# A change to a kernel

A Trainium2 kernel in raw Bass. Each change is traced through the code before it is run; then its result is given, and at the end why.

## The inputs

From the reference program:

~~~python
D_MODEL = 1024
BATCH = 1
SEQ = 512
DEPTH = 1
GRID_W = 64
CTX_LEN = 256
DA_HEADS = 4
DA_HEAD_DIM = 64
DA_V_DIM = 2 * DA_HEAD_DIM
DA_WIDTH = DA_HEADS * DA_V_DIM
HG_HEADS = 4
HG_HEAD_DIM = 128
HG_WIDTH = HG_HEADS * HG_HEAD_DIM
MIX_WIDTH = DA_WIDTH + HG_WIDTH
IN_WIDTH = 3 * DA_WIDTH + 5 * HG_WIDTH
SPLITS = (DA_WIDTH, 2 * DA_WIDTH, 3 * DA_WIDTH, 3 * DA_WIDTH + HG_WIDTH,
          3 * DA_WIDTH + 2 * HG_WIDTH, 3 * DA_WIDTH + 3 * HG_WIDTH, 3 * DA_WIDTH + 4 * HG_WIDTH)
CTX_KV_END = 3 * DA_WIDTH + 3 * HG_WIDTH
CTX_SPLITS = (DA_WIDTH, 2 * DA_WIDTH, 2 * DA_WIDTH + HG_WIDTH, 2 * DA_WIDTH + 2 * HG_WIDTH)
CHUNK = 64
Q_BLOCK = 128
N_EXPERTS = 16
CAPACITY_FACTOR = 2
EXPERT_FF = 1024
ROPE_THETA = 10000.0
NORM_EPS = 1e-6
N_MIXERS = 3
N_LAYERS_A = len(range(0, DEPTH, N_MIXERS))
N_LAYERS_B = len(range(1, DEPTH, N_MIXERS))
N_LAYERS_C = len(range(2, DEPTH, N_MIXERS))
RMS_EPS = 1e-6
D_FF = 4 * D_MODEL
CONV_W = 4
GDN_DK = 128
GDN_DV = 128
def setup_inputs(seed=0):
    out = dict(first_inputs(seed))
    for name, value in second_inputs(seed + 1).items():
        if name != "x":
            out[name + "_2"] = value
    return out
def setup_inputs(seed=0):
    import zlib
    import numpy as np
    out = dict(_drawn_inputs(seed))
    spreads = {}
    factors = {'norm_post_ffn': 3.047,
     'norm_mix_g_2': 3.326,
     'norm_mlp_g_2': 11.962,
     'gdn_o_norm_g_2': 18.12,
     'final_norm_g_2': 7.689}
    for name, (base, spread) in spreads.items():
        noise = np.random.default_rng([zlib.crc32(name.encode()), seed]).standard_normal(out[name].shape)
        drawn = base * np.exp(spread * noise) if base else spread * noise
        out[name] = jnp.asarray(drawn.astype(out[name].dtype))
    for name, factor in factors.items():
        out[name] = (out[name] * factor).astype(out[name].dtype)
    return out
~~~

## The kernel

This version passes the check below. Parts that the changes do not touch are left out, as marked.

~~~python
import math
import numpy as np
import concourse.bass as bass
import concourse.mybir as mybir
F32 = mybir.dt.float32
F32R = mybir.dt.float32r
U8 = mybir.dt.uint8
ALU = mybir.AluOpType
ACT = mybir.ActivationFunctionType
BF16 = mybir.dt.bfloat16
FLOOR = -32768.0
AX = mybir.AxisListType
P = 128
D = 1024
KD = D // P
T = 512
TC = 256
TT = T // P
# ... lines 19 to 21 left out
COLS = 512
# ... lines 23 to 34 left out
KB = 1024
# ... lines 36 to 39 left out
S_ADA, S_IN, S_REST, S_OUT, S_EXP, S_GIN, S_GOUT, S_MLP, S_END = 0, 4, 12, 20, 22, 118, 126, 128, 144
# ... lines 41 to 52 left out
    after = (i[:, None] > i[None, :]).astype(np.float32)
# ... lines 54 to 69 left out
    both = (up + low)[:half, :-1, :half]
# ... lines 71 to 78 left out
def allocate(nc):
# ... lines 80 to 88 left out
    m.after = m.table[:, 3 * P:4 * P]
# ... lines 90 to 109 left out
    m.gate1 = place("gate1", [P, D], at)
# ... lines 111 to 126 left out
    m.bank = nc.alloc_psum_tensor("bank", [P, 8, COLS], F32)
    return m
def slab_source(I, s):
# ... lines 130 to 137 left out
    if s < S_EXP:
        return cut(I["w_out"][0], s - S_OUT)
    if s < S_GIN:
        name, e, r = EXPERT_SLABS[s - S_EXP]
        w = I[{"g": "w_gate", "u": "w_up", "d": "w_down"}[name]]
        return w[0, e, r * COLS:(r + 1) * COLS, :].rearrange("(p k) n -> p k n", p=P)
    if s < S_GOUT:
        return cut(I["gdn_w_in_2"][0], s - S_GIN)
    if s < S_MLP:
# ... lines 147 to 153 stand in the diff
    if S_IN <= s < S_OUT:
        return s % 2
    if S_EXP <= s < S_GIN:
        n = s - S_EXP
        return ONCE if n == SLOTS else EXPERT_SLOTS[(n - (n > SLOTS)) % SLOTS]
# ... lines 159 to 163 left out
def stream(eng, m, I, first, last, freed=None):
    for s in range(first, last):
        if freed is not None and slab_before(s) is not None:
            eng.wait_ge(*freed(slab_before(s)))
        eng.dma_start(slab_tile(m, s), slab_source(I, s)).then_inc(m.slab_loaded[slot_of(s)], 16)
# ... lines 169 to 176 left out
def shaped(part, by_rows):
    return part[:, :].rearrange("p (k n) -> p k n", n=COLS if by_rows else P)
def product3(pe, out, a, b, start, stop):
    for i, (x, y) in enumerate(((a[0], b[0]), (a[0], b[1]), (a[1], b[0]))):
        mm = pe.matmul(out, x, y, start=(start and i == 0), stop=(stop and i == 2))
# ... lines 182 to 189 left out
def modulation(nc, m, I):
# ... lines 191 to 195 left out
    xn = m.xn1
# ... lines 197 to 200 left out
    bank = m.bank
# ... lines 202 to 219 left out
    with nc.Block() as block:
        @block.sync
        def _(sp):
# ... lines 223 to 233 left out
            stream(sp, m, I, 0, 4)
# ... lines 235 to 237 left out
            stream(sp, m, I, S_IN + 1, S_IN + 2, lambda s: (ada_done, s + 1))
# ... lines 239 to 244 left out
        def _(pe):
            def turn(k):
                if k >= 2:
                    pe.wait_ge(lat_out, k - 1)
                    pe.wait_ge(ctx_out, k - 1)
                b = 4 + 2 * (k % 2)
                for t in range(AT):
                    if k == 0:
                        pe.wait_ge(xn_ready, t + 1)
                    o = bank[:, b + 1, t * P:(t + 1) * P] if t < CT else bank[:, b, (t - CT) * P:(t - CT + 1) * P]
                    mm = pe.transpose(o, xn[:, t, k * P:(k + 1) * P], m.ident)
                mm.then_inc(turned, 1)
# ... lines 257 to 261 left out
            for s in range(S_IN):
# ... lines 263 to 266 left out
                if s == 1:
                    for k in range(4):
                        turn(k)
                if s == 2:
                    for k in range(4, KD):
                        turn(k)
# ... lines 273 to 292 left out
        def _(dve):
# ... lines 294 to 304 left out
            for t in range(AT):
                dve.tensor_scalar(xn[:, t, :], x[:, t, :], rstd[:, t:t + 1], None, ALU.mult).then_inc(xn_ready, 1)
# ... lines 307 to 318 left out
def project_in(nc, m, I):
    bank = m.bank
# ... lines 321 to 325 left out
    quarters = []
# ... lines 327 to 550 left out
def attention(nc, m, I):
    bank, q, k, v, out = m.bank, m.proj["qT"], m.proj["kT"], m.proj["v"], m.mix_da
    SCALE = HD ** -0.5
    units = [(h, t) for h in range(HEADS) for t in range(TT)]
    N = len(units)
# ... lines 556 to 559 left out
    st = m.arena("softmax_stats", [P, 5, N, 2], 119)
# ... lines 561 to 577 left out
    with nc.Block() as block:
# ... lines 579 to 582 left out
        def _(pe):
            def turn(w):
                pe.wait_ge(diff_ready, w + 1)
                if w:
                    pe.wait_ge(diffT_ready, 2 * w)
                if w >= 2:
                    pe.wait_ge(pv_out, w - 1)
                for i, (b, first, count) in enumerate(HALVES):
                    for j in range(count):
                        mm = pe.transpose(bank[:, b, j * P:(j + 1) * P], a[:, w % 2, (first + j) * P:(first + j + 1) * P], m.ident)
                    mm.then_inc(turned, 1)
# ... lines 594 to 675 left out
def recurrence(nc, m, I):
    bank, q, hv = m.bank, m.proj["hqT"], m.proj["hv"]
    z = (m.proj["zf"], m.proj["zb"])
    kl, qr, S = m.kl, m.qr, m.states
# ... lines 680 to 695 left out
    orders = ([0, 1, 2, 3, 4], [1, 0, 5, 4, 3])
# ... lines 697 to 723 left out
    with nc.Block() as block:
# ... lines 725 to 871 left out
        def _(act):
# ... lines 873 to 888 left out
                    act.wait_ge(total_ready[d], 4)
                    act.wait_ge(q_side[d], 4)
                act.activation(kT[d][:, c, :], bank[:, 2 + g % 4, :], ACT.Copy).then_inc(kT_ready, 1)
            act.wait_ge(read_out, cross)
# ... lines 893 to 899 stand in the diff
        m.sem(f"{tag}_{s}") for s in ("ready", "squared", "rooted", "inverse", "gated", "added")]
    n.summed = m.sem(f"{tag}_summed")
    n.squared2, n.rooted2, n.inverse2, n.scaled, n.scaled_act, n.turned = [
# ... lines 903 to 908 stand in the diff
            return (x[:, t, :].rearrange("p (r q j) -> p r q j", r=2, j=4)[:, i],
                    xn[:, t, :].rearrange("p (r j q) -> p r q j", r=2, j=4)[:, i])
        return x[:, t, cols], xn[:, t, cols]
    def cols(i):
# ... lines 913 to 919 stand in the diff
    def act_second(act, t):
        act.wait_ge(n.added, t + 1)
        act.activation(xn[:, t, :], x[:, t, :], ACT.Square, accum_out=st[:, 5, t:t + 1]).then_inc(n.squared2, 1)
        act.wait_ge(n.squared2, t + 1)
        act.activation(st[:, 6, t:t + 1], st[:, 5, t:t + 1], ACT.Sqrt, bias=m.eps[:, :], scale=1.0 / D).then_inc(n.rooted2, 1)
        if weight is None:
            src, dst = part(t, 1)
            act.wait_ge(n.inverse2, t + 1)
            act.activation(dst, src, ACT.Copy, scale=st[:, 7, t:t + 1]).then_inc(n.scaled_act, 1)
    def dve_gate(dve, t):
        for i in range(2):
            dve.wait_ge(n.squared, 2 * t + i + 1)
            if i:
                dve.tensor_tensor(st[:, 2, t:t + 1], st[:, 0, t:t + 1], st[:, 1, t:t + 1], ALU.add).then_inc(n.summed, 1)
            dve.tensor_tensor(gated(t)[:, cols(i)], bank[:, 2 * t + i, :], gate[:, cols(i)], ALU.mult).then_inc(n.gated, 1)
    def dve_add(dve, t):
        if gate is None:
            dve.wait_ge(n.ready, 2 * t + 2)
            dve.tensor_tensor(x[:, t, :], x[:, t, :], total(t), ALU.add).then_inc(n.added, 1)
            return
        dve.wait_ge(n.rooted, t + 1)
        dve.reciprocal(st[:, 4, t:t + 1], st[:, 3, t:t + 1]).then_inc(n.inverse, 1)
        dve.wait_ge(n.inverse, t + 1)
        dve.wait_ge(n.gated, 2 * t + 2)
        dve.scalar_tensor_tensor(out=x[:, t, :], in0=gated(t), scalar=st[:, 4, t:t + 1], in1=x[:, t, :],
                                 op0=ALU.mult, op1=ALU.add).then_inc(n.added, 1)
    def dve_second(dve, t):
        dve.wait_ge(n.rooted2, t + 1)
        dve.reciprocal(st[:, 7, t:t + 1], st[:, 6, t:t + 1]).then_inc(n.inverse2, 1)
        dve.wait_ge(n.inverse2, t + 1)
        if weight is None:
            src, dst = part(t, 0)
            dve.tensor_scalar(dst, src, st[:, 7, t:t + 1], None, ALU.mult).then_inc(n.scaled, 1)
        else:
            dve.scalar_tensor_tensor(out=xn[:, t, :], in0=x[:, t, :], scalar=st[:, 7, t:t + 1], in1=weight[:, :],
                                     op0=ALU.mult, op1=ALU.mult).then_inc(n.scaled, 1)
    def turn(pe, t):
        pe.wait_ge(n.scaled, t + 1)
        if weight is None:
            pe.wait_ge(n.scaled_act, t + 1)
        for k in range(KD):
            mm = pe.transpose(bank[:, 2 * t + k // 4, (k % 4) * P:(k % 4 + 1) * P], xn[:, t, k * P:(k + 1) * P], m.ident)
            if k % 4 == 3:
                mm.then_inc(n.turned, 1)
    n.act_first, n.act_second, n.dve_gate, n.dve_add, n.dve_second, n.turn = act_first, act_second, dve_gate, dve_add, dve_second, turn
    return n
def split_steps(m, tag, turned, parts):
    bank = m.bank
# ... lines 968 to 982 left out
    return n
AHEAD = 4
def ahead_product(pe, m, u, w, h, cols):
    for k in range(KD):
# ... lines 987 to 992 stand in the diff
    sel = m.cos.rearrange("p (g n) -> p g n", g=4)
    sel_ready, gates_ready, gates_out, cols_ready, quarter_in = [
        m.sem(f"rest_{n}") for n in ("sel_ready", "gates", "gates_out", "cols", "quarter_in")]
    mod_ready, a2_ready = m.sem("rest_mod"), m.sem("a2_ready")
# ... lines 997 to 999 left out
    o_ready, squared, summed, rooted, inverse, gated_out, da_scaled = [
        m.sem(f"mix_{n}") for n in ("o_ready", "squared", "summed", "rooted", "inverse", "gated", "da_scaled")]
# ... lines 1002 to 1007 left out
    w_hi_out, w_lo_out = m.sem("out_w_hi_ready"), m.sem("out_w_lo_ready")
    mix_turned, mix_hi, mix_lo = m.sem("mix_turned"), m.sem("mixT_hi_ready"), m.sem("mixT_lo_ready")
# ... lines 1010 to 1012 left out
    m.x_kept = m.sem("x2_kept")
    m.w_router = m.arena("w_router", [P, KD, 32], 117)
    fold = m.arena("fold_groups", [P, EXPERTS], 102.5)
    partial = m.arena("logit_parts", [P, 2, P], 103)
# ... lines 1017 to 1023 stand in the diff
    def weight(half, g):
        return m.ring[:, (S_OUT + half) % RING, 4 * g:4 * g + 4, :]
    def weight_lo(half):
        return w_lo[:, half]
    def turned_half(t, i):
        return bank[:, turn_bank[t] + i, :].rearrange("p (k n) -> p k n", n=P)
    with nc.Block() as block:
        @block.sync
        def _(sp):
            sp.dma_start(m.vecs[:, V_PREFFN:V_PREFFN + KD].rearrange("p (r j) -> p r j", r=2),
                         I["norm_pre_ffn"][0, :].rearrange("(r p j) -> p r j", r=2, j=4)).then_inc(quarter_in, 16)
            sp.dma_start(m.x[:, :, :], I["x"][0].rearrange("(t p) d -> p t d", p=P)).then_inc(x_in, 16)
            sp.wait_ge(zeroed, 1)
            for r in range(2):
                sp.dma_start(m.w_router[:, 4 * r:4 * r + 4, 0:EXPERTS],
# ... lines 1039 to 1052 stand in the diff
        @block.tensor
        def _(pe):
            def turn_mix(t):
                pe.wait_ge(gated_out, t + 1)
                for k in range(KD):
                    src = da[:, t, k * P:(k + 1) * P] if k < HEADS else hg[:, t, (k - HEADS) * P:(k - HEADS + 1) * P]
                    mm = pe.transpose(turned_half(t, k // 4)[:, k % 4, :], src, m.ident)
                    if k % 4 == 3:
                        mm.then_inc(mix_turned, 1)
# ... lines 1062 to 1065 left out
            def product_hi(t, half):
                out = bank[:, 2 * t + half, :]
                cols = slice(t * P, (t + 1) * P)
                pe.wait_ge(mix_hi, 2 * t + 2)
                pe.wait_ge(w_hi_out, 2 * half + 2)
                for k in range(KD):
                    pe.matmul(out, m.mixT[:, k, cols], w_hi[:, half, k, :], start=(k == 0), stop=False)
                pe.wait_ge(mix_lo, 2 * t + 2)
                for k in range(KD):
                    pe.matmul(out, a_lo[:, t % 2, k, :], w_hi[:, half, k, :], start=False, stop=False)
            def product_lo(t, half):
                out = bank[:, 2 * t + half, :]
                cols = slice(t * P, (t + 1) * P)
                pe.wait_ge(w_lo_out, 2 * half + 2)
                for k in range(KD):
                    mm = pe.matmul(out, m.mixT[:, k, cols], weight_lo(half)[:, k, :], start=False, stop=(k == KD - 1))
                mm.then_inc(n.ready, 1)
            def logits(t):
                pe.wait_ge(h_act, t + 1)
                pe.wait_ge(h_dve, t + 1)
                if t == 0:
                    pe.wait_ge(m.router_in, 32)
                for k in range(KD):
                    g = 32 * (k % 4)
                    mm = pe.matmul(bank[g:g + 32, 1, t * P:(t + 1) * P], m.w_router[:, k, :], m.h2T[:, k, t * P:(t + 1) * P],
                                   start=(k < 4), stop=(k >= 4), skip_group_check=True)
                mm.then_inc(parts_ready, 1)
            def folded(t):
                pe.wait_ge(parts_out, t + 1)
                if t == 0:
                    pe.wait_ge(fold_ready, 1)
                pe.matmul(bank[:, 0, t * EXPERTS:(t + 1) * EXPERTS], partial[:, t % 2, :], fold[:, :], start=True, stop=True)
# ... lines 1098 to 1106 left out
            turn_mix(0)
# ... lines 1108 to 1110 left out
            product_hi(0, 0)
            product_hi(0, 1)
            turn_mix(1)
            product_lo(0, 0)
            pe.wait_ge(gates_out, 1)
            gates(1)
            product_lo(0, 1)
            pe.wait_ge(gates_out, 2)
            for b in range(2):
                for j in range(4):
                    mm = pe.transpose(bank[:, 6 + b, j * P:(j + 1) * P],
# ... lines 1122 to 1144 stand in the diff
                if g == 0:
                    slab_wait(act, m, S_OUT + half)
                act.activation(w_hi[:, half, 4 * g:4 * g + 4, :], weight(half, g), ACT.Copy,
                               scale=m.mix_w[:, 4 * g:4 * g + 1]).then_inc(w_hi_out, 1)
# ... lines 1149 to 1168 left out
            def square(c):
                act.wait_ge(o_ready, c + 1)
                if c >= 2:
                    act.wait_ge(summed, c - 1)
                act.activation(sq[:, c % 2, :], bank[:, c, :], ACT.Square).then_inc(squared, 1)
            def root(c):
                act.wait_ge(summed, c + 1)
# ... lines 1176 to 1190 left out
            gate_rows(0, m.gate1[:, :])
# ... lines 1192 to 1205 left out
        def _(dve):
            def rest(half, g):
                dve.wait_ge(w_hi_out, 2 * half + g + 1)
                dve.scalar_tensor_tensor(out=weight_lo(half)[:, 4 * g:4 * g + 4, :], in0=weight(half, g), scalar=m.mix_w[:, 4 * g:4 * g + 1],
                                         in1=w_hi[:, half, 4 * g:4 * g + 4, :], op0=ALU.mult, op1=ALU.subtract).then_inc(w_lo_out, 1)
            def mix_rest(t):
                for i in range(2):
                    dve.wait_ge(mix_hi, 2 * t + i + 1)
                    dve.tensor_tensor(a_lo[:, t % 2, 4 * i:4 * i + 4, :], turned_half(t, i), m.mixT[:, 4 * i:4 * i + 4, t * P:(t + 1) * P],
                                      ALU.subtract).then_inc(mix_lo, 1)
# ... lines 1216 to 1228 left out
            def total_squares(c):
                dve.wait_ge(squared, c + 1)
                dve.tensor_reduce(ss[:, c, :], heads(sq[:, c % 2, :]), AX.X, ALU.add).then_inc(summed, 1)
# ... lines 1232 to 1259 left out
            for t in range(TT):
                if t and t + 1 < TT:
                    mix_rest(t + 1)
                if t == 1:
                    dve.wait_ge(cols_ready, 1)
                    for b in range(2):
                        g = 2 - 2 * b
                        cols = bank[:, 6 + b, :].rearrange("p (j g r) -> p g j r", j=4, r=32)[:, g:g + 2, :, 0]
                        dve.tensor_copy(m.mod[:, 16 + 8 * b:24 + 8 * b, 0].rearrange("p (g j) -> p g j", j=4), cols).then_inc(mod_ready, 1)
                    dve.wait_ge(mod_ready, 2)
# ... lines 1270 to 1280 left out
def route(nc, m, I):
    bank = m.bank
    E = EXPERTS
    lg = m.arena("logits", [P, TT, E], 81)
    ex = m.arena("logit_exp", [P, TT, E], 81.5)
    aff = m.aff
    st = m.arena("router_stats", [P, 3, TT], 82.5)
# ... lines 1288 to 1297 left out
    place_turned = m.sem("place_turned")
    logit_less = m.sem("logit_less_max")
    m.mix_norm_in = m.sem("mix_norm_in")
    with nc.Block() as block:
# ... lines 1302 to 1308 stand in the diff
        def _(pe):
            pe.wait_ge(aff_ready, 1)
            for t in range(TT):
                mm = pe.transpose(bank[0:E, 1, t * P:(t + 1) * P], aff[:, t, :], m.ident)
# ... lines 1313 to 1322 left out
        def _(dve):
# ... lines 1324 to 1326 left out
            link(dve.tensor_reduce(st[:, 0, :], raw, AX.X, ALU.max))
            dve.tensor_tensor(lg[:, :, :], raw, st[:, 0, :].unsqueeze(2).to_broadcast([P, TT, E]), ALU.subtract).then_inc(logit_less, 1)
            dve.wait_ge(expd, 1)
            link(dve.tensor_reduce(st[:, 1, :], ex[:, :, :], AX.X, ALU.add))
            link(dve.reciprocal(st[:, 2, :], st[:, 1, :]))
            dve.tensor_tensor(aff[:, :, :], ex[:, :, :], st[:, 2, :].unsqueeze(2).to_broadcast([P, TT, E]), ALU.mult).then_inc(aff_ready, 1)
# ... lines 1333 to 1342 left out
def output_norms(m, done):
    bank, x, xn = m.bank, m.x, m.xn3
    last = EXPERTS // 2 - 1
    st = m.arena("out2_stats", [P, 8, TT], 110)
    unused = m.arena("root_of_eps", [P, 1], 104)
    weight = m.table[:, 4 * P:4 * P + 2 * T]
# ... lines 1349 to 1353 left out
    n = norm_steps(m, "out2", x, xn, st, m.gate2, lambda t: m.moe[:, t, :], weight)
# ... lines 1355 to 1376 left out
    def sync(sp):
        for t in range(TT):
            sp.wait_ge(n.added, t + 1)
            sp.dma_start(m.x_spill[:, t, :], x[:, t, :]).then_inc(m.spilled, 16)
    def tensor(pe):
        for t in range(TT):
# ... lines 1383 to 1385 left out
            for half in range(2):
                cols = slice(half * COLS, (half + 1) * COLS)
                for part in range(2):
                    pe.wait_ge(done[part], 2 * EXPERTS)
                    mm = pe.matmul(bank[:, 2 * t + half, :], m.spread[:, last % 2, t * P:(t + 1) * P],
                                   m.y[part][:, cols], start=False, stop=(part == 1))
                mm.then_inc(n.ready, 1)
# ... lines 1393 to 1396 left out
        n.turn(pe, 0)
        n.turn(pe, 1)
        start(0)
        n.turn(pe, 2)
        start(1)
        start(2)
        n.turn(pe, 3)
# ... lines 1404 to 1446 left out
def experts(nc, m, I):
    bank = m.bank
# ... lines 1449 to 1457 left out
    spread_ready = m.sem("spread_ready")
# ... lines 1459 to 1461 left out
    g_half, u_half, y_half = m.sem("expert_gate_half"), m.sem("expert_up_half"), m.sem("expert_down_half")
    g_ready = m.sem("expert_gate")
    u_ready = m.sem("expert_up")
# ... lines 1465 to 1471 left out
    y_lo = m.sem("expert_out_lo_ready")
    spread_out = m.sem("pair_spread_out")
    summed = m.sem("expert_sum_added")
    at = {slab: S_EXP + n for n, slab in enumerate(EXPERT_SLABS)}
    NS = 2 * TT
    tail = output_norms(m, (y_hi, y_lo))
    X_AFTER = max(s for s in range(S_EXP, S_GIN) if slot_of(s) == 7)
    def used(s):
        name, e, r = EXPERT_SLABS[s - S_EXP]
        return {"g": (g_half, g_ready), "u": (u_half, u_ready), "d": (y_half, y_ready)}[name][r], e + 1
    with nc.Block() as block:
        @block.sync
        def _(sp):
            stream(sp, m, I, S_EXP + SLOTS + 1, S_GIN + 2, used)
            sp.wait_ge(*used(X_AFTER))
            sp.dma_start(m.x[:, :, :], m.x_spill[:, :, :]).then_inc(m.x_back, 16)
            stream(sp, m, I, S_GIN + 2, S_GIN + RING, used)
            tail.sync(sp)
        @block.tensor
        def _(pe):
            def gather(i):
                pe.wait_ge(onehot_ready, i + 1)
                if i >= 2:
                    pe.wait_ge(summed, NS * (i - 1))
                for k in range(KD):
                    for t in range(TT):
                        mm = pe.matmul(bank[:, k // 4, (k % 4) * P:(k % 4 + 1) * P], m.xn2[:, t, k * P:(k + 1) * P],
                                       m.onehot[:, t, :], start=(t == 0), stop=(t == TT - 1))
                mm.then_inc(gathered, 1)
                for t in range(TT):
                    pe.transpose(bank[:, 2, t * P:(t + 1) * P], m.onehot[:, t, :], m.ident)
                for t in range(TT):
# ... lines 1504 to 1510 stand in the diff
                    for k in range(4):
                        for half in range(2):
# ... lines 1513 to 1519 stand in the diff
                    mm = pe.transpose(bank[:, 6, c * P:(c + 1) * P], hid[:, c * P:(c + 1) * P], m.ident)
                mm.then_inc(hid_turned, 1)
            def down_product(e):
                pe.wait_ge(hidT_ready, e + 1)
                if e:
                    pe.wait_ge(y_lo, 2 * e)
                for r in range(2):
                    s = at["d", e, r]
                    slab_wait(pe, m, s)
                    for k in range(4):
                        for half in range(2):
                            mm = pe.matmul(bank[half * H:(half + 1) * H, 7, :], hidT[:, k, r * H:(r + 1) * H],
# ... lines 1532 to 1548 stand in the diff
                    if e % 2 == 0:
                        pe.wait_ge(xin_a, e // 2 + 1)
                        pe.wait_ge(xin_v, e // 2 + 1)
                        pe.wait_ge(spread_ready, e // 2 + 1)
# ... lines 1553 to 1568 stand in the diff
                    down_product(e - 1)
            tail.sums(pe, 1)
            tail.tensor(pe)
        @block.scalar
        def _(act):
            def take_in(i):
# ... lines 1575 to 1580 left out
                if i >= 2:
                    act.wait_ge(spread_out, NS * (i - 1))
                act.activation(m.spread[:, i % 2, :], bank[:, 2, :], ACT.Copy).then_inc(spread_ready, 1)
# ... lines 1584 to 1588 left out
            for e in range(EXPERTS + 1):
                if e < EXPERTS:
                    act.wait_ge(g_ready, e + 1)
# ... lines 1592 to 1601 left out
                if e:
                    i, r = divmod(e - 1, 2)
                    act.wait_ge(y_ready, e)
                    if i and r == 0:
                        act.wait_ge(spread_out, NS * i)
# ... lines 1607 to 1611 left out
        def _(dve):
# ... lines 1613 to 1627 left out
            def add_pair(i):
                for q in range(NS):
                    t, n = divmod(q, 2)
                    dst = m.moe[:, t, n * COLS:(n + 1) * COLS]
                    dve.wait_ge(spread_out, NS * i + q + 1)
                    if i:
                        dve.wait_ge(summed, NS * (i - 1) + q + 1)
                        dve.tensor_tensor(dst, dst, bank[:, q % 2, :], ALU.add).then_inc(summed, 1)
                    else:
                        dve.tensor_copy(dst, bank[:, q % 2, :]).then_inc(summed, 1)
            mark(0)
            take_in(0)
            for e in range(EXPERTS + 1):
                if e < EXPERTS:
# ... lines 1642 to 1647 left out
                    dve.wait_ge(u_ready, e + 1)
# ... lines 1649 to 1657 left out
                if e:
                    i, r = divmod(e - 1, 2)
                    for half in range(2):
                        dst = slice(r * H, (r + 1) * H), slice(half * COLS, (half + 1) * COLS)
                        dve.wait_ge(y_hi, 2 * (e - 1) + half + 1)
                        dve.tensor_tensor(m.y[1][dst], bank[half * H:(half + 1) * H, 7, :], m.y[0][dst], ALU.subtract).then_inc(y_lo, 1)
            tail.vector(dve)
def gdn_project(nc, m, I):
    bank = m.bank
# ... lines 1667 to 1683 left out
    zeroed, fold_ready, parts_ready, parts_out, folded, rates_out = [
        m.sem(f"rates_{n}") for n in ("zeroed", "fold", "parts", "parts_out", "folded", "out")]
# ... lines 1686 to 1690 left out
    with nc.Block() as block:
        @block.sync
        def _(sp):
# ... lines 1694 to 1697 left out
            stream(sp, m, I, S_GIN + RING, S_GIN + RING + 1)
# ... lines 1699 to 1701 left out
        def _(pe):
# ... lines 1703 to 1713 left out
            for q in range(AHEAD, QKV):
# ... lines 1715 to 1723 left out
                if q == AHEAD:
# ... lines 1725 to 1729 left out
                    mm.then_inc(folded, 1)
# ... lines 1731 to 1787 left out
        def _(act):
# ... lines 1789 to 1797 left out
            for u in range(QKV):
# ... lines 1799 to 1803 left out
                if u == AHEAD:
                    act.wait_ge(folded, 1)
# ... lines 1806 to 1821 left out
            for n in range(2):
                for t in range(TT):
# ... lines 1824 to 1827 left out
                    act.activation(m.gate[:, t, n * COLS:(n + 1) * COLS], bank[:, 4 * n + t, :], ACT.Copy).then_inc(gate_out, 1)
# ... lines 1829 to 1834 left out
def gdn_pairs(nc, m, I):
    bank = m.bank
# ... lines 1837 to 1864 left out
    squared, k_out, v_out, summed, rooted = [m.sem(f"gdn_{n}") for n in ("squared", "k_out", "v_out", "sums", "rooted")]
# ... lines 1866 to 1886 left out
    with nc.Block() as block:
# ... lines 1888 to 1900 left out
        def _(pe):
            def turn(n):
                kind, h = flat[n]
                if n >= 2:
                    prior = flat[n - 2][0]
                    if prior in (K, Q):
                        pe.wait_ge(squared, count((K, Q), n - 1))
                    if prior == K:
                        pe.wait_ge(k_out, count((K,), n - 1))
                    if prior == V:
                        pe.wait_ge(v_out, count((V,), n - 1))
                    if prior == G:
                        pe.wait_ge(g_exp, 1)
                if kind == G:
                    for t in range(TT):
                        for i, tri in enumerate((m.upto, m.after, m.ones[:, :])):
                            at = (3 * t + i) * GH
                            mm = pe.matmul(bank[:, 6 + n % 2, at:at + GH], tri, m.g[:, t, :], start=True, stop=True)
                    mm.then_inc(g_sums, 1)
                    return
                for t in range(TT):
                    mm = pe.transpose(unit_bank(n)[:, t, :], m.qkvT[:, first_row[kind] + h, t * P:(t + 1) * P], m.ident)
                mm.then_inc(turned, 1)
# ... lines 1924 to 1955 left out
        def _(act):
            def take(n):
# ... lines 1958 to 1967 left out
                if u >= 2:
                    act.wait_ge(summed, u - 1)
# ... lines 1970 to 1974 left out
            for p in range(NP):
# ... lines 1976 to 1988 left out
                if p == 2:
                    act.wait_ge(summed, GH)
                    act.activation(length[:, :, :], ss[:, 0], ACT.Sqrt, bias=m.eps[:, :]).then_inc(rooted, 1)
        @block.vector
        def _(dve):
            link = chain(dve, step)
            def take(n):
# ... lines 1996 to 2005 left out
                dve.tensor_reduce(ss[:, 0 if kind == K else 1, :, h:h + 1], sq[:, u % 2, :].rearrange("p (t x) -> p t x", t=TT),
                                  AX.X, ALU.add).then_inc(summed, 1)
            def neg_beta(hh):
                hs = slice(4 * hh, 4 * hh + 4)
                dve.wait_ge(summed, 4 * hh + 4)
# ... lines 2011 to 2048 left out
            dve.wait_ge(summed, 2 * GH)
# ... lines 2050 to 2053 left out
def gdn_inverse(nc, m, I):
    bank = m.bank
# ... lines 2056 to 2059 left out
    w_in, sig, gated = m.sem("gdn_norm_w_in"), m.sem("gdn_gate_sig_ready"), m.sem("gdn_gated")
# ... lines 2061 to 2068 left out
    N = len(rounds)
# ... lines 2070 to 2083 left out
    with nc.Block() as block:
# ... lines 2085 to 2088 left out
        def _(pool):
# ... lines 2090 to 2095 left out
            for t in range(TT):
                pool.wait_ge(sig, t + 1)
                pool.tensor_tensor(m.gate[:, t, :], m.gate[:, t, :], sg[:, :], ALU.mult).then_inc(gated, 1)
                pool.wait_ge(gated, t + 1)
# ... lines 2100 to 2102 left out
        def _(pe):
# ... lines 2104 to 2134 left out
            def turn(r):
                l, c = rounds[r]
                pe.wait_ge(merged, r + 1)
                if r >= 2:
                    pe.wait_ge(lower_out, r - 1)
                for g in range(G):
                    mm = pe.transpose(bank[:, 6 + r % 2, g * P:(g + 1) * P], upper[:, c, g].rearrange("p s n -> p (s n)"), m.ident)
                mm.then_inc(lower_ready, 1)
# ... lines 2143 to 2156 left out
        def _(act):
# ... lines 2158 to 2175 left out
            for r in range(TT, N + 1):
# ... lines 2177 to 2183 left out
                if at == 1 and t < TT:
                    if t:
                        act.wait_ge(gated, t)
                    act.activation(sg[:, :], m.gate[:, t, :], ACT.Sigmoid).then_inc(sig, 1)
# ... lines 2188 to 2213 left out
def gdn_scan(nc, m, I):
    bank = m.bank
    NB = TT * 2
    S = m.arena("gdn_state", [P, 2, COLS], 112)
# ... lines 2218 to 2222 left out
    gate = m.gate_steps = gate_steps(m)
# ... lines 2224 to 2335 left out
def gate_steps(m):
    o, gate = m.vtok, m.gate
# ... lines 2338 to 2342 left out
    n.squared, n.added, n.summed, n.rooted, n.inverse, n.scaled, n.done = [
        m.sem(f"gdn_gate_{s}") for s in ("squared", "added", "summed", "rooted", "inverse", "scaled", "done")]
    def heads(v):
        return v.rearrange("p (h n) -> p h n", n=P)
    def act_square(act, t):
        if t:
            act.wait_ge(n.added, t)
        act.activation(sq[:, :], o[:, t, :], ACT.Square).then_inc(n.squared, 1)
    def dve_sum(dve, t):
        dve.wait_ge(n.squared, t + 1)
        dve.tensor_reduce(ss[:, t, :], heads(sq[:, :]), AX.X, ALU.add).then_inc(n.added, 1)
        dve.wait_ge(n.added, t + 1)
        dve.tensor_tensor(ss[:, t, :], ss[:, t, :], m.q_eps[:, t, :], ALU.add).then_inc(n.summed, 1)
    def act_root(act, t):
        act.wait_ge(n.summed, t + 1)
# ... lines 2358 to 2367 left out
    def dve_gate(dve, t):
        dve.wait_ge(n.scaled, t + 1)
        dve.tensor_tensor(o[:, t, :], o[:, t, :], gate[:, t, :], ALU.mult).then_inc(n.done, 1)
# ... lines 2371 to 2373 left out
def gdn_project_out(nc, m, I):
    bank = m.bank
    x_in = m.sem("x3_again")
    weight = m.arena("mlp_norm_rows", [P, D], 112)
    st = m.arena("out3_stats", [P, 8, TT], 121.5)
# ... lines 2379 to 2388 left out
    gate = m.gate_steps
# ... lines 2390 to 2400 left out
    with nc.Block() as block:
        @block.sync
        def _(sp):
            sp.dma_start(m.x[:, :, :], m.x_spill).then_inc(x_in, 16)
            sp.dma_start(weight[:, :], I["norm_mlp_g_2"][0:1, :].partition_broadcast(P)).then_inc(weight_in, 16)
            for b, (gated, turned) in enumerate(((2, 2), (2, 2), (TT, 2), (TT, TT))):
                sp.wait_ge(gate.done, gated)
                sp.wait_ge(o_turned, 2 * turned)
                sp.dma_start(raw[b][:, :, :], slab_source(I, S_MLP)[:, :, b * P:(b + 1) * P]).then_inc(raw_in[b], 16)
            sp.wait_ge(n.ready, 2 * TT)
# ... lines 2411 to 2413 left out
        def _(pe):
# ... lines 2415 to 2418 left out
            def turn_gated(t):
                pe.wait_ge(gate.done, t + 1)
# ... lines 2421 to 2424 left out
            def product_whole(half):
# ... lines 2426 to 2431 left out
                mm.then_inc(n.ready, 1)
            def product_hi(t, half):
                out = bank[:, 2 * t + half, :]
                pe.wait_ge(o_hi, 2 * t)
                pe.wait_ge(o_lo, 2 * t)
                pe.wait_ge(m.gout_split, 4 * half + 4)
                for k in range(KD):
                    pe.matmul(out, og_hi[:, t % 2, k, :], gout_hi[:, half, k, :], start=(k == 0), stop=False)
                for k in range(KD):
                    pe.matmul(out, og_lo[:, t % 2, k, :], gout_hi[:, half, k, :], start=False, stop=False)
            def product_lo(t, half):
                pe.wait_ge(gout_rest, 4 * half + 4)
                for k in range(KD):
                    mm = pe.matmul(bank[:, 2 * t + half, :], og_hi[:, t % 2, k, :], gout_lo[:, half, k, :], start=False, stop=(k == KD - 1))
                mm.then_inc(n.ready, 1)
# ... lines 2447 to 2469 left out
        def _(act):
            def take(t):
                for i in range(2):
                    act.wait_ge(o_turned, 2 * t + i + 1)
                    if t >= 2:
                        act.wait_ge(n.ready, 2 * (t - 1))
# ... lines 2476 to 2505 left out
        def _(dve):
# ... lines 2507 to 2524 left out
            dve.wait_ge(n.ready, 1)
# ... lines 2526 to 2529 left out
            dve.wait_ge(n.ready, 2)
# ... lines 2531 to 2553 left out
def mlp(nc, m, I, out):
    bank, x = m.bank, m.x
    GROUPS = D_FF // D
# ... lines 2557 to 2564 left out
    st = m.small("final_stats", [P, 5, TT], 4 * KB)
    early, late = slice(0, COLS), slice(COLS, D)
    quarters = [(S_MLP + 4 * g + j, i, g, j - 2 if j >= 2 else None) for g in range(GROUPS) for j in range(4) for i in range(4)]
# ... lines 2568 to 2572 left out
    added = m.sem("mlp_added")
# ... lines 2574 to 2579 left out
        return sum(n is None for _, _, _, n in quarters[:q])
    with nc.Block() as block:
# ... lines 2582 to 2592 left out
        def _(pe):
            for u in range(AHEAD):
                ahead_product(pe, m, u, [shaped(b, False) for b in bufs[u]], h_parts, slice(T // 2, T)).then_inc(used, 1)
            for q, (s, i, g, n) in list(enumerate(quarters))[AHEAD:]:
# ... lines 2597 to 2605 left out
                else:
                    pe.wait_ge(up_lo, 8 * g + 2 * i + 2)
                    for t in range(TT):
                        if i == 0 and 2 * g + n:
                            pe.wait_ge(added, (2 * g + n - 1) * TT + t + 1)
# ... lines 2611 to 2618 left out
        def _(act):
            def leading(q):
# ... lines 2621 to 2623 left out
                act.activation(shaped(bufs[q % NB][0], n is not None), slab_part(m, s, i, n is not None), ACT.Copy).then_inc(w_hi, 1)
# ... lines 2625 to 2636 left out
            def weighted_part(t):
                act.wait_ge(inverse, t + 1)
                act.wait_ge(weighted, t + 1)
                act.activation(x[:, t, early], x[:, t, early], ACT.Copy, scale=st[:, 2, t:t + 1]).then_inc(by_act, 1)
            for t in range(TT):
                act.wait_ge(added, (2 * GROUPS - 2) * TT + t + 1)
# ... lines 2643 to 2646 left out
                act.activation(junk[:, t % 2, early], x[:, t, early], ACT.Square, accum_out=st[:, 3, t:t + 1]).then_inc(early_sums, 1)
            for t in range(TT):
                act.wait_ge(added, (2 * GROUPS - 1) * TT + t + 1)
                if t >= 2:
                    act.wait_ge(sums, t - 1)
                act.activation(junk[:, t % 2, late], x[:, t, late], ACT.Square, accum_out=st[:, 4, t:t + 1]).then_inc(sums, 1)
                act.wait_ge(sums, t + 1)
                act.wait_ge(early_bias, t + 1)
                act.activation(st[:, 1, t:t + 1], st[:, 4, t:t + 1], ACT.Sqrt, bias=st[:, 0, t:t + 1], scale=1.0 / D).then_inc(roots, 1)
# ... lines 2656 to 2666 left out
        def _(dve):
            def rest(q):
# ... lines 2669 to 2671 left out
                dve.tensor_tensor(lo, slab_part(m, s, i, n is not None), hi, ALU.subtract).then_inc(w_lo, 1)
            def weigh():
                dve.wait_ge(w_in, 16)
                for t in range(TT):
                    dve.wait_ge(early_sums, t + 1)
                    dve.tensor_scalar(st[:, 0, t:t + 1], st[:, 3, t:t + 1], 1.0 / D, EPS, ALU.mult, ALU.add).then_inc(early_bias, 1)
                    dve.tensor_tensor(x[:, t, early], x[:, t, early], w[:, early], ALU.mult).then_inc(weighted, 1)
            def finish(t):
                dve.wait_ge(roots, t + 1)
                dve.reciprocal(st[:, 2, t:t + 1], st[:, 1, t:t + 1]).then_inc(inverse, 1)
# ... lines 2682 to 2684 left out
            for q, (s, i, g, n) in enumerate(quarters):
# ... lines 2686 to 2689 left out
                elif i == 3:
                    for t in range(TT):
# ... lines 2692 to 2696 left out
                        dve.tensor_tensor(o, o, bank[:, 4 + t, :], ALU.add).then_inc(added, 1)
# ... lines 2698 to 2714 left out
        mm = pe.matmul(m.bank[q:q + 32, b + g // 4, :], m.silu_c[:, k, :], w[:, g * COLS:(g + 1) * COLS],
                       start=(k == first), stop=(k == last), skip_group_check=True)
# ... lines 2717 to 2724 left out
def build(nc, I, out, stop=None, dump=None):
# ... lines 2726 to 2746 left out
    m.xn2 = m.arena("xn2", [P, TT, D], 48)
# ... lines 2748 to 2751 left out
    m.spread = m.arena("spread", [P, 2, T], 90, F32R)
# ... lines 2753 to 2757 left out
    m.x_spill = nc.dram_tensor("x3_spill", (P, TT, D), F32).ap()
    m.qkvT = m.arena("qkvT", [P, 3 * GH, T], 48)
    m.gate = m.arena("gdn_gate", [P, TT, D], 96)
# ... lines 2761 to 2805 left out
    I = {name: nc.dram_tensor(name, a.shape, mybir.dt.from_np(a.dtype), kind="ExternalInput").ap()
         for name, a in arrays.items()}
# ... lines 2808 to 2811 left out
~~~

## The check

Each version is built for the chip and then run in the instruction-level simulator with its race detector on. The run must end, and the outputs must be finite and agree with the reference within bounds. A version can fail by a data race, a semaphore race, a deadlock, NaN or inf, wrong values, a read of memory that it has not written, or a refusal by the build. The simulator fills memory that was never written with NaN and refuses most reads of bytes that still belong to an earlier tile.

## Change 1, to the kernel above

~~~diff
--- before.py
+++ after.py
@@ -147,7 +147,7 @@
         return cut(I["gdn_w_out_2"][0], s - S_GOUT)
     r, n = divmod(s - S_MLP, 4)
     return cut(I["mlp_w1_2"][0], 2 * r + n) if n < 2 else cut(I["mlp_w2_2"][0], n - 2, r)
-EXPERT_SLOTS = (3, 0, 1, 7, 4, 5, 6, 2)
+EXPERT_SLOTS = (2, 0, 3, 1, 4, 5, 6, 7)
 SLOTS = len(EXPERT_SLOTS)
 ONCE, MLP_FIRST = 8, 9
 def slot_of(s):
@@ -893,7 +893,7 @@
             for i in range(2):
                 act.activation(m.scores[i * B:(i + 1) * B, :, :].rearrange("p h (c n) -> p (h c) n", n=P)[:, :, i * B:(i + 1) * B],
                                near[i * B:(i + 1) * B], ACT.Copy)
-def norm_steps(m, tag, x, xn, st, gate=None, gated=None, weight=None, quarters=False):
+def norm_steps(m, tag, x, xn, st, gate=None, gated=None, weight=None, quarters=False, order=None):
     bank = m.bank
     n = Shared()
     n.ready, n.squared, n.rooted, n.inverse, n.gated, n.added = [
@@ -903,6 +903,8 @@
         m.sem(f"{tag}_{s}") for s in ("squared2", "rooted2", "inverse2", "scaled", "scaled_act", "turned")]
     def total(t):
         return bank[:, 2 * t:2 * t + 2, :].rearrange("p a n -> p (a n)")
+    def ready_by(t, i):
+        return (order.index((t, i)) if order else 2 * t + i) + 1
     def part(t, i):
         cols = slice(i * COLS, (i + 1) * COLS)
         if quarters:
@@ -913,7 +915,7 @@
         return slice(i * COLS, (i + 1) * COLS)
     def act_first(act, t):
         for i in range(2):
-            act.wait_ge(n.ready, 2 * t + i + 1)
+            act.wait_ge(n.ready, ready_by(t, i))
             act.activation(xn[:, t, cols(i)], bank[:, 2 * t + i, :], ACT.Square, accum_out=st[:, i, t:t + 1]).then_inc(n.squared, 1)
         act.wait_ge(n.summed, t + 1)
         act.activation(st[:, 3, t:t + 1], st[:, 2, t:t + 1], ACT.Sqrt, bias=m.eps[:, :], scale=1.0 / D).then_inc(n.rooted, 1)
@@ -987,6 +989,7 @@
         mm = product3(pe, m.bank[:, u, cols], (w[0][:, k, :], w[1][:, k, :]), (h[0][:, k, cols], h[1][:, k, cols]),
                       k == 0, k == KD - 1)
     return mm
+PRODUCTS = ((0, 0), (0, 1), (1, 0), (1, 1), (2, 0), (3, 0), (2, 1), (3, 1))
 def mix_and_project(nc, m, I):
     bank, hv, hg, da = m.bank, m.proj["hv"], m.proj["hg"], m.mix_da
     sq = m.arena("mix_square", [P, 2, COLS], 24)
@@ -1017,7 +1020,7 @@
     zeroed, fold_ready, parts_ready, parts_out = [m.sem(f"router_{n}") for n in ("zeroed", "fold", "parts", "parts_out")]
     gated = m.arena("out1_gated", [P, 2, D], 94)
     st = m.arena("out1_stats", [P, 8, TT], 102)
-    n = norm_steps(m, "out1", m.x, m.xn2, st, m.gate1, lambda t: gated[:, t % 2, :], quarters=True)
+    n = norm_steps(m, "out1", m.x, m.xn2, st, m.gate1, lambda t: gated[:, t % 2, :], quarters=True, order=PRODUCTS)
     h_act, h_dve = m.sem("h2_by_act"), m.sem("h2_by_dve")
     def heads(v):
         return v.rearrange("p (h v) -> p h v", v=P)
@@ -1039,14 +1042,17 @@
                              I["w_router"][0].rearrange("(r p j) e -> r p j e", r=2, j=4)[r]).then_inc(m.router_in, 16)
             sp.wait_ge(gated_out, TT)
             stream(sp, m, I, S_EXP + 5, S_EXP + 6)
-            for t in range(TT - 1):
+            def spill(t):
                 sp.wait_ge(n.added, t + 1)
                 sp.dma_start(m.x_spill[:, t, :], m.x[:, t, :]).then_inc(m.x_kept, 16)
+            spill(0)
+            sp.wait_ge(n.ready, PRODUCTS.index((3, 0)) + 1)
+            stream(sp, m, I, S_EXP, S_EXP + 2)
+            spill(1)
             sp.wait_ge(n.ready, 2 * TT)
-            stream(sp, m, I, S_EXP, S_EXP + 1)
-            stream(sp, m, I, S_EXP + 1, S_EXP + 3, lambda s: (n.ready, 2 * TT))
-            sp.wait_ge(n.added, TT)
-            sp.dma_start(m.x_spill[:, TT - 1, :], m.x[:, TT - 1, :]).then_inc(m.x_kept, 16)
+            stream(sp, m, I, S_EXP + 2, S_EXP + 5)
+            for t in range(2, TT):
+                spill(t)
         @block.gpsimd
         def _(pool):
             pool.memset(m.w_router[:, :, :], 0.0).then_inc(zeroed, 1)
@@ -1122,23 +1128,35 @@
                                       m.rest_rows[:, b, :].rearrange("p (q j) -> p j q", j=4)[:, j, :], m.ident)
             mm.then_inc(cols_ready, 1)
             pe.wait_ge(gated_out, TT)
-            for t in range(1, TT):
-                product_hi(t, 0)
-                product_lo(t, 0)
-                if t + 1 < TT:
-                    if t + 1 == TT - 1:
-                        pe.wait_ge(mod_ready, 2)
-                    turn_mix(t + 1)
-                if t >= 2:
-                    folded(t - 2)
-                n.turn(pe, t - 1)
-                product_hi(t, 1)
-                product_lo(t, 1)
-                logits(t - 1)
-            folded(TT - 2)
-            n.turn(pe, TT - 1)
-            logits(TT - 1)
-            folded(TT - 1)
+            product_hi(1, 0)
+            product_lo(1, 0)
+            turn_mix(2)
+            n.turn(pe, 0)
+            product_hi(1, 1)
+            product_lo(1, 1)
+            logits(0)
+            pe.wait_ge(mod_ready, 2)
+            turn_mix(3)
+            pe.wait_ge(mix_lo, 6)
+            product_hi(2, 0)
+            product_lo(2, 0)
+            folded(0)
+            pe.wait_ge(mix_lo, 8)
+            product_hi(3, 0)
+            product_lo(3, 0)
+            n.turn(pe, 1)
+            product_hi(2, 1)
+            product_lo(2, 1)
+            logits(1)
+            product_hi(3, 1)
+            product_lo(3, 1)
+            folded(1)
+            n.turn(pe, 2)
+            logits(2)
+            folded(2)
+            n.turn(pe, 3)
+            logits(3)
+            folded(3)
         @block.scalar
         def _(act):
             def leading(half, g):
@@ -1302,7 +1320,6 @@
         @block.sync
         def _(sp):
             sp.wait_ge(m.x_kept, 16 * TT)
-            stream(sp, m, I, S_EXP + 3, S_EXP + 5)
             stream(sp, m, I, S_EXP + 6, S_EXP + 9)
             sp.dma_start(m.table[:, 4 * P:4 * P + 2 * T], I["norm_mix_g_2"][0:1, :].partition_broadcast(P)).then_inc(m.mix_norm_in, 16)
         @block.tensor
@@ -1504,7 +1521,8 @@
                     mm = pe.matmul(bank[:, 3, 0:2], m.onehot[:, t, :], m.aff[:, t, 2 * i:2 * i + 2],
                                    start=(t == 0), stop=(t == TT - 1))
                 mm.then_inc(onehot_used, 1)
-            def up_product(e, name, b, part_ready, ready):
+            def up_product(e, name, b, part_ready, ready, between=()):
+                pieces = iter(between)
                 for r in range(2):
                     s = at[name, e, r]
                     slab_wait(pe, m, s)
@@ -1513,7 +1531,11 @@
                             mm = pe.matmul(bank[half * H:(half + 1) * H, b, :], xin[:, 4 * r + k, (e % 2) * H:(e % 2 + 1) * H],
                                            expert_slab(m, s)[:, k, half * COLS:(half + 1) * COLS],
                                            start=(r == 0 and k == 0), stop=(r == 1 and k == 3), skip_group_check=True)
-                    mm.then_inc(ready if r else part_ready, 1)
+                        if k == 3:
+                            mm.then_inc(ready if r else part_ready, 1)
+                        piece = next(pieces, None)
+                        if piece is not None:
+                            spread_piece(*piece)
             def turn_hidden(e):
                 pe.wait_ge(hid_ready, e + 1)
                 for c in range(4):
@@ -1532,17 +1554,17 @@
                                            expert_slab(m, s)[:, k, half * COLS:(half + 1) * COLS],
                                            start=(r == 0 and k == 0), stop=(r == 1 and k == 3), skip_group_check=True)
                     mm.then_inc(y_ready if r else y_half, 1)
-            def spread_pair(i):
-                pe.wait_ge(spread_ready, i + 1)
-                pe.wait_ge(y_lo, 4 * (i + 1))
-                for q in range(NS):
-                    t, n = divmod(q, 2)
-                    if q >= 2:
-                        pe.wait_ge(summed, NS * i + q - 1)
-                    for part in range(2):
-                        mm = pe.matmul(bank[:, q % 2, :], m.spread[:, i % 2, t * P:(t + 1) * P],
-                                       m.y[part][:, n * COLS:(n + 1) * COLS], start=(part == 0), stop=(part == 1))
-                    mm.then_inc(spread_out, 1)
+            def spread_piece(i, q):
+                t, n = divmod(q, 2)
+                if q == 0:
+                    pe.wait_ge(spread_ready, i + 1)
+                    pe.wait_ge(y_lo, 4 * (i + 1))
+                if q >= 2:
+                    pe.wait_ge(summed, NS * i + q - 1)
+                for part in range(2):
+                    mm = pe.matmul(bank[:, q % 2, :], m.spread[:, i % 2, t * P:(t + 1) * P],
+                                   m.y[part][:, n * COLS:(n + 1) * COLS], start=(part == 0), stop=(part == 1))
+                mm.then_inc(spread_out, 1)
             gather(0)
             for e in range(EXPERTS + 1):
                 if e < EXPERTS:
@@ -1553,16 +1575,15 @@
                         pe.wait_ge(slot_aff_ready, 4 * (e // 2 + 1))
                     if e >= 2:
                         pe.wait_ge(hid_ready, e - 1)
-                    up_product(e, "g", 2 + 2 * (e % 2), g_half, g_ready)
-                    if e % 2 and e >= 3:
-                        spread_pair((e - 3) // 2)
+                    spread = [((e - 3) // 2, q) for q in range(NS)] if e % 2 and e >= 3 else []
+                    up_product(e, "g", 2 + 2 * (e % 2), g_half, g_ready, [None, None] + spread[:6])
                 if e:
                     turn_hidden(e - 1)
                 if e == EXPERTS:
                     pe.wait_ge(summed, NS * (PAIRS - 1))
                     tail.sums(pe, 0)
                 if e < EXPERTS:
-                    up_product(e, "u", 3 + 2 * (e % 2), u_half, u_ready)
+                    up_product(e, "u", 3 + 2 * (e % 2), u_half, u_ready, spread[6:])
                 if e % 2 and e < EXPERTS - 1:
                     gather(e // 2 + 1)
                 if e:
~~~

### Trace

1. The hunks in order.
   - `EXPERT_SLOTS` becomes (2,0,3,1,4,5,6,7), a permutation of the same eight slots.
   - `norm_steps` gains `order`, and `ready_by` changes the two `n.ready` waits in `act_first`.
   - `PRODUCTS` is added and passed to "out1".
   - The sync queue of `mix_and_project` reorders spills and slab loads.
   - The PE loop over t is unrolled: banks 0 to 7, `mix_lo`, `mod_ready`, `parts_out`.
   - `route` loses the load of S_EXP+3 and S_EXP+4.
   - `spread_pair` becomes `spread_piece`, woven into `up_product` (banks 0 and 1, `spread_out`, `summed`).

2. Does `ready_by` match the PE's order? `mm.then_inc(n.ready, 1)` sits in `product_lo`. The new order is lo(0,0), lo(0,1), lo(1,0), lo(1,1), lo(2,0), lo(3,0), lo(2,1), lo(3,1), which is exactly `PRODUCTS`. For t=2 the waits are 5 and 7; for t=3 they are 6 and 8. The Trainium skill's TensorE page says that matmuls start and complete in program order, so each count names one product. The other "out" users have `order=None` and keep 2t+i+1.

3. Are all slabs still loaded once? S_EXP+5 after `gated_out`; S_EXP and +1 at ready 6; +2 to +4 at ready 8; +6 to +8 in `route`. The nine are complete, and S_EXP+9 onward stays in `experts`.

4. Which buffer does each early load overwrite? S_EXP goes to slot 2 and +1 to slot 0, both after six products. What remains is (2,1) and (3,1), reading `w_hi[:, 1]`, `weight_lo(1)`, `mixT` and `a_lo`. The order 2,0 then 3,1 fits half 0 in slots 2 and 0 and half 1 in 3 and 1, but the placements of `w_hi`, `w_lo`, `mixT` and `h2T` are left out. No printed line contradicts it. Slot 4 is loaded at ready 8. If it is the raw w_out slab, its readers precede `w_hi_out` and `w_lo_out`, which the products wait on.

5. Slot 7 is tied to `m.x` by `X_AFTER`. Slot 7 now belongs to n=7, loaded in `route` after `x_kept` reaches 16*TT, so all four spills have landed. At the end, n=88 has index 87%8=7, so `X_AFTER` is S_EXP+88, earlier than the old n=92. The sync queue still waits on `used(X_AFTER)` before reading x back. Each expert load still follows the slab eight before it, through `slab_before`.

6. Can the moved transposes hit a bank in use? `turn_mix(3)` follows `mod_ready` 2, as before, so the column banks 6 and 7 have been read. In the old order it came after lo(2,0) in bank 4 with banks 2 and 3 live, so its banks are 6 and 7. Products (3,0) and (3,1) write those banks after `mix_lo` 8, and `product_hi` also waits for `mix_hi` 8; both readers are finished. Banks 4 and 5 are similarly closed by `mix_lo` 6.

7. `a_lo[:, t % 2]`: `mix_rest(2)` overwrites half 0 after `turn_mix(2)`, which is issued after the t=0 products. `mix_rest(3)` overwrites half 1 after `turn_mix(3)`, now behind lo(1,1). Then (2,0),(2,1) read half 0 and (3,0),(3,1) half 1, with no later writer.

8. Does `mix_lo` 8 before `n.turn(1)` deadlock? DVE runs `mix_rest(3)` at the head of its t=2 trip. Its t=1 trip must not wait for `n.turn(1)`. The modulation columns that the h2 scaling needs are only copied at t=1, so the scaling of tile 0 cannot lie in trip 0; the scaling appears to lag one trip, and tile 1's falls in trip 2, after `mix_rest(3)`. Gating of tile 1 needs ready 3 and 4, already issued. The ACT order around `mix_hi` for t=3 is left out; an ACT queue that took tile 1's h2, or both squares of tile 2, first would hang. Nothing printed shows that order.

9. `folded(0)` waits `parts_out` 1. It came before `n.turn(1)` and (2,1) in the old code and still does; `logits(0)` precedes it. `folded(1)` is now after (3,1), later than before. Bank 1 is rewritten by `logits(1)` after `folded(0)`, `logits(2)` after `folded(1)`, `logits(3)` after `folded(2)`, so each read of the bank is closed. `partial[:, t % 2]` is rewritten for t=2 only after `logits(2)`, behind `folded(0)`.

10. `n.turn(2)` and `n.turn(3)` write banks 4,5 and 6,7 after `n.scaled` of that tile, which follows `dve_gate` and `act_first` reading those banks. `n.turn(1)` likewise for banks 2 and 3. Closed.

11. The weave, e=3: `[None, None] + spread[:6]` has eight entries, and the piece is taken once per (r,k), eight times. Pieces 0 to 5 follow k=2 of r=0 up to k=3 of r=1; pieces 6 and 7 follow k=0 and k=1 of the "u" product. `k == 3` places the increment after both halves, once per r as before. Even e gives an empty list. For e=15, i=6 and all eight pieces run.

12. Do the pieces stop? Piece 0 waits `y_lo` 4, from experts 0 and 1, whose last DVE work belongs to trip 2 and needs `down_product(1)`, issued at e=2. Pieces from q=2 wait `summed`. Because the old PE needed `summed` before "u", DVE adds before its wait on `u_ready`. DVE now blocks at q=6 until PE passes `turn_hidden(2)`, which needs `hid_ready` 3 from DVE trip 2. No cycle forms. The "u" increment follows pieces 6 and 7 in the same queue.

13. Banks and operands: the pieces start groups in banks 0 and 1 while "g" or "u" accumulates in 4 or 5; the skill's PSUM page limits the clearing to the bank written. Gather(2) after "u" waits `summed` 8, so banks 0 and 1 have been read. `m.y` is rewritten by ACT only after `spread_out` 8i. At e=16 `summed` 56 covers seven pairs.

14. The forecast leans to a pass. The riskiest new access is the load into slots 2 and 0 at ready 6 while (2,1) and (3,1) are pending; the wait `PRODUCTS.index((3, 0)) + 1` closes it for half 0's weights. The remaining doubts are that unseen placement, which would race, and the unseen ACT order of step 8, which would hang.

Verdict before the run: it passes the check (chance of passing: 68 in 100).

### Result

The version passed the check. It also gave the right result on a Trainium2 chip.

## Why change 1 passed

A near version failed with a data race:

~~~text
PsumBankConflict: PSUM bank conflict (core 0): PE WRITE(bank) and the earlier DVE READ(bank) both use PSUM bank 6, partitions 0-31, and nothing orders them: the earlier instruction is DVE instruction #392 and engine PE is only synchronized with DVE instructions through #390.
Prior Instruction I-4757 : DVE TensorTensor wait:S[mixT_hi_ready]>=7 out=[dt.float32r@mixT_lo_4069_set+1024:[[2048, 128], [1, 512]]] in=[dt.float32@bank_set+3072:[[4096, 128], [1, 512]], dt.float32r@mixT_88_set+384:[[4096, 128], [512, 4], [1, 128]]] op=AluOpType.subtract  update:S[mixT_lo_ready]++1
[cut]
~~~

From that version to this one:

~~~diff
--- before.py
+++ after.py
@@ -1136,9 +1136,11 @@
             product_lo(1, 1)
             logits(0)
+            pe.wait_ge(mod_ready, 2)
+            turn_mix(3)
+            pe.wait_ge(mix_lo, 6)
             product_hi(2, 0)
             product_lo(2, 0)
-            pe.wait_ge(mod_ready, 2)
-            turn_mix(3)
             folded(0)
+            pe.wait_ge(mix_lo, 8)
             product_hi(3, 0)
             product_lo(3, 0)
~~~

The weak point is `product_hi(3, 0)`. It writes `bank[:, 2 * t + half, :]`, bank 6, where `turn_mix(3)` put the transposes that DVE's `mix_rest(3)` reads. Its own `pe.wait_ge(mix_lo, 2 * t + 2)` stands after its first eight matmuls, so it protects `a_lo` but not the bank. In hunk 8 the added `pe.wait_ge(mix_lo, 8)` comes before the product, and `mix_lo` reaches 8 only after both halves of `mix_rest(3)`.

The near version lacked that line. Its message names a DVE subtract that waits for `mixT_hi_ready` >= 7 (2*3+0+1) and reads `bank_set+3072`, which is bank 6 (3072/512), against a PE write to bank 6. PE was ordered only through DVE #390, and the read is #392. The PE instruction is not printed; it is likely the first matmul of `product_hi(3, 0)`.

In the kernel before the change `logits(1)` stood between `turn_mix(3)` and that product. Its wait on `h_dve` 2 likely followed `mix_rest(3)` on DVE; those lines are left out. Here `product_hi(3, 0)` precedes `logits(1)`, so the explicit wait must replace it.

The rule that two engines may not use one bank and quadrant unordered comes from the message and the Trainium skill's PSUM page.

The trace in hindsight. The forecast was right. Step 6 decided it: `mix_lo` 8 before (3,0) puts both DVE readers of banks 6 and 7 ahead of the write. The message confirms bank 6 for tile 3, which step 6 had inferred with `turn_bank` left out. Step 14 named another access as the riskiest, while the near version broke at bank 6.

One count in step 5 is false: for n = 9 to 16 the earlier slab in the same slot is nine before, not eight, because `slot_of` gives n = 8 the slot `ONCE`; the ordering argued there does not depend on it.

Step 4 (buffer placement), step 8 (ACT order and the lag of the scaling) and step 12 (place of the adds in DVE's trip) rested on left-out lines. The pass settles the race and hang doubts for the simulator. On the chip it shows one right result. Whether `mix_lo` 6 alone is needed was not run.

To carry over. When a PE product into a PSUM bank is moved ahead of a step whose wait had also covered that bank's last reader, check that a wait on that reader stands before the product's first matmul, not only before a later operand.
